# A change to a kernel

A Trainium2 kernel in raw Bass. Each change is traced through the code before it is run; then its result is given, and at the end why.

## The inputs

From the reference program:

~~~python
D_MODEL = 1024
BATCH = 1
SEQ = 256
DEPTH = 2
N_MIXERS = 2
N_A = (DEPTH + N_MIXERS - 1) // N_MIXERS
N_B = DEPTH // N_MIXERS
RWKV_HEAD = 64
RWKV_HEADS = D_MODEL // RWKV_HEAD
D_DECAY_LORA = max(32, int(round(1.8 * D_MODEL ** 0.5 / 32)) * 32)
D_AAA_LORA = max(32, int(round(1.8 * D_MODEL ** 0.5 / 32)) * 32)
D_MV_LORA = max(32, int(round(1.3 * D_MODEL ** 0.5 / 32)) * 32)
D_GATE_LORA = max(32, int(round(0.6 * D_MODEL ** 0.8 / 32)) * 32)
GN_EPS = RWKV_HEAD * 1e-5
ATT_HEADS = 16
ATT_HEAD_DIM = D_MODEL // ATT_HEADS
KV_LATENT = 128
IDX_HEADS = 8
IDX_DIM = 64
TOPK_MAX = 256
TOPK_DIV = 4
Q_BLOCK = 128
DSA_PROJ = ATT_HEADS * ATT_HEAD_DIM + KV_LATENT + IDX_HEADS * IDX_DIM + IDX_DIM + IDX_HEADS
REL_BUCKETS = 32
REL_MAX_DIST = 128
FFN_HIDDEN = -(-8 * D_MODEL // (3 * 256)) * 256
DEEPNORM_ALPHA = (2 * DEPTH) ** 0.25
DEEPNORM_BETA = (8 * DEPTH) ** -0.25
LN_EPS = 1e-5
DEPTH_2 = 4
N_MIXERS_2 = 3
N_FOX_LAYERS = (DEPTH_2 + 2) // 3
def setup_inputs(seed=0):
    out = dict(first_inputs(seed))
    for name, value in second_inputs(seed + 1).items():
        if name != "x":
            out[name + "_2"] = value
    return out
def setup_inputs(seed=0):
    import zlib
    import numpy as np
    out = dict(_drawn_inputs(seed))
    spreads = {}
    factors = {'rwkv_w1': 5.678,
     'rwkv_w2': 6.048,
     'rwkv_a1': 2.706,
     'rwkv_a2': 2.688,
     'rwkv_k_k': 5.525,
     'rwkv_k_a': 3.451,
     'rwkv_lnx_g': 4.338,
     'rwkv_lnx_b': 4.184,
     'dsa_kv_norm': 6.44,
     'fox_q_gain_2': 8.0,
     'fox_k_gain_2': 8.0,
     'gla_o_gain_2': 4.555,
     'gdn_o_gain_2': 5.702}
    for name, (base, spread) in spreads.items():
        noise = np.random.default_rng([zlib.crc32(name.encode()), seed]).standard_normal(out[name].shape)
        drawn = base * np.exp(spread * noise) if base else spread * noise
        out[name] = jnp.asarray(drawn.astype(out[name].dtype))
    for name, factor in factors.items():
        out[name] = (out[name] * factor).astype(out[name].dtype)
    return out
~~~

## The kernel

This version passes the check below. Parts that the changes do not touch are left out, as marked.

~~~python
from contextlib import ExitStack, contextmanager
import numpy as np
import concourse.bass as bass
from concourse import mybir
F32 = mybir.dt.float32
F32R = mybir.dt.float32r
U32 = mybir.dt.uint32
ALU = mybir.AluOpType
ACT = mybir.ActivationFunctionType
AX_X = mybir.AxisListType.X
P = 128
T = 256
# ... lines 13 to 15 left out
COLS = 512
KG = 4
NRAW = 3
NSPL = 3
F = 2816
# ... lines 21 to 58 left out
class Core:
    def __init__(self, nc, a, ctx):
# ... lines 61 to 73 left out
        self.raw = self.fixed("w_raw", [P, NRAW, KG, COLS])
        self.s0 = self.at
        top = end // 128 * 128
        size = NSPL * KG * COLS * 4
        self.lo_at, self.hi_at = top - size, top - 2 * size
        self.htl_at = self.hi_at - 8192
        self.hth_at = self.htl_at - 8192
        self.s1 = self.hth_at
        self.s2 = top
# ... lines 83 to 85 left out
        self.lo_done = ctx.enter_context(nc.semaphore("w_lo_done"))
        self.used = ctx.enter_context(nc.semaphore("w_split_used"))
# ... lines 88 to 91 left out
        self.chunks, self.jobs, self.mod = [], {}, {}
        self.ahead, self.rings = {}, None
# ... lines 94 to 100 left out
    def place(self, name, shape, offset, dt=F32):
        n = int(np.prod(shape[1:])) * 4
        assert offset + n <= 229344, (name, offset, n)
        self.names += 1
        return self.nc.alloc_sbuf_tensor_at(f"{name}_{self.names}", shape, dt, offset=offset)
    def split_rings(self):
        return (self.place("w_hi", [P, NSPL, KG, COLS], self.hi_at, F32R),
                self.place("w_lo", [P, NSPL, KG, COLS], self.lo_at, F32R))
    def act_pair(self, at_hi=None, n=KD):
        hi = self.hth_at if at_hi is None else at_hi
# ... lines 111 to 115 left out
    def plan(self, name, w, blocks, direct=False):
        ktot = w.shape[0] // P
        job = []
        for cols in blocks:
# ... lines 120 to 122 left out
            for k0 in range(0, ktot, KG):
                nk = min(KG, ktot - k0)
                g = len(self.chunks)
                kind = sum(c["direct"] == direct for c in self.chunks)
                self.chunks.append(dict(g=g, slot=g % NRAW, direct=direct, idx=kind, k0=k0, nk=nk,
# ... lines 128 to 130 left out
        self.jobs.setdefault(name, []).extend(job)
    def landed(self, c):
        return 16 * sum(len(d["cols"]) for d in self.chunks[:c["g"] + 1] if d["slot"] == c["slot"])
    def issue(self, sp, upto):
        upto = min(upto, len(self.chunks))
        while self.issued < upto:
# ... lines 137 to 143 left out
            for c0, n in c["cols"]:
                src = c["w"][c["k0"] * P:(c["k0"] + c["nk"]) * P, c0:c0 + n].rearrange("(k p) n -> p k n", p=P)
                sp.dma_start(self.raw[:, c["slot"], 0:c["nk"], at:at + n], src).then_inc(self.wsem[c["slot"]], 16)
# ... lines 147 to 151 left out
    def split_hi(self, act, hi, c):
        s = c["idx"] % NSPL
        act.wait_ge(self.wsem[c["slot"]], self.landed(c))
        if c["idx"] >= NSPL:
            act.wait_ge(self.used, c["idx"] - NSPL + 1)
        self.nc.scalar.copy(hi[:, s, 0:c["nk"], 0:c["width"]],
                            self.raw[:, c["slot"], 0:c["nk"], 0:c["width"]]).then_inc(self.hi_done, 1)
    def split_lo(self, dve, hi, lo, c):
        s = c["idx"] % NSPL
        dve.wait_ge(self.hi_done, c["idx"] + 1)
        if c["idx"] >= NSPL:
            dve.wait_ge(self.used, c["idx"] - NSPL + 1)
        self.nc.vector.tensor_tensor(lo[:, s, 0:c["nk"], 0:c["width"]], self.raw[:, c["slot"], 0:c["nk"], 0:c["width"]],
                                     hi[:, s, 0:c["nk"], 0:c["width"]].bitcast(F32), ALU.subtract).then_inc(self.lo_done, 1)
    def keep_warm(self, n, bank=3, moving=None):
        moving = self.con[:, 0:COLS] if moving is None else moving
        for _ in range(n):
            self.nc.tensor.matmul(self.ps[:, bank, :], self.c("ident"), moving, start=True, stop=True)
    def products(self, c, j, t, hi, lo, xh, xl, out, start, stop):
        nc, s, w, k, tok = self.nc, c["idx"] % NSPL, c["width"], c["k0"] + j, slice(t * P, t * P + P)
        nc.tensor.matmul(out(t)[:, 0:w], xh[:, k, tok], hi[:, s, j, 0:w], start=start, stop=False)
        nc.tensor.matmul(out(t)[:, 0:w], xh[:, k, tok], lo[:, s, j, 0:w], start=False, stop=False)
        return nc.tensor.matmul(out(t)[:, 0:w], xl[:, k, tok], hi[:, s, j, 0:w], start=False, stop=stop)
    def mm_block(self, pe, blk, hi, lo, xh, xl, out, ready=None, stop=True, between=None, inner=None):
        for i, c in enumerate(blk):
            pe.wait_ge(self.lo_done, c["idx"] + 1)
            for t in range(NT):
                if ready is not None:
                    ready(t, c["k0"] + c["nk"])
                for j in range(c["nk"]):
                    r = self.products(c, j, t, hi, lo, xh, xl, out, c is blk[0] and j == 0,
# ... lines 183 to 189 left out
    def mm_tiles(self, pe, blk, hi, lo, xh, xl, out, tail, tile0=None, ready=None, between=None):
        head, tail = blk[:len(blk) - tail], blk[len(blk) - tail:]
        self.mm_block(pe, head, hi, lo, xh, xl, out, ready, stop=False)
        for t in range(NT):
            for i, c in enumerate(tail):
# ... lines 195 to 198 left out
                for j in range(c["nk"]):
                    end = c is tail[-1] and j == c["nk"] - 1
                    r = self.products(c, j, t, hi, lo, xh, xl, out, not head and i == 0 and j == 0, end)
# ... lines 202 to 211 left out
        def sem(what):
            if what not in sems:
                sems[what] = nc.alloc_semaphore(f"{name}_{what}", num=self.numbers.pop(0))
            return sems[what]
# ... lines 216 to 224 left out
        self.eng, self.sem, self.n = eng, sem, 0
# ... lines 226 to 236 left out
class Ada:
    def __init__(self, core, at, items, sums, turn, turn_at=0, depth=2):
        self.core, self.items, self.depth = core, items, depth
# ... lines 240 to 242 left out
        self.part = [core.place("ada_part", [P, COLS], spot) for spot in spots[0:len(items)]]
    def pe_sums(self, pe, sem, n):
        core = self.core
# ... lines 246 to 248 left out
        for c in core.mod[l, b]:
            pe.wait_ge(core.wsem[c["slot"]], core.landed(c))
            for j in range(c["nk"]):
                k = c["k0"] + j
                r = core.nc.tensor.matmul(self.sums[32 * j:32 * j + 32, :], core.condz[:, k, :],
                                          core.raw[:, c["slot"], j, :], start=(k < KG), stop=(k >= KG))
            r.then_inc(core.direct, 1)
    def pe_turn(self, pe, sem, n):
        core = self.core
# ... lines 258 to 263 left out
        core = self.core
# ... lines 265 to 269 left out
    def dve_cols(self, dve, sem):
        core, nb = self.core, COLS // P
        one = lambda b: 0.0 if b // 2 in (SH1, SH2) else 1.0
        dve.wait_ge(sem("ada_turn"), len(self.items))
        n = 0
        while n < len(self.items):
            l, b = self.items[n]
            m = n + 1
            while m < len(self.items) and self.items[m] == (l, b + m - n) and one(b + m - n) == one(b):
                m += 1
            w = nb * (m - n)
            core.nc.vector.scalar_tensor_tensor(core.modc[:, l, nb * b:nb * b + w], self.turned[:, nb * n:nb * n + w], one(b),
                                                core.cols[:, ADA_B + 48 * l + nb * b:ADA_B + 48 * l + nb * b + w],
                                                ALU.add, ALU.add).then_inc(sem("ada_cols"), 1)
            n = m
class AdaRows:
    def __init__(self, core, gate, columns, share, at):
        self.core, self.columns = core, columns
        self.items = [(gate, 2 * GT2), (gate, 2 * GT2 + 1)] + columns
# ... lines 289 to 292 left out
        self.slot = [core.c("buckets"), core.c("gram_mask")]
        if columns:
            self.slot += [core.place("ada_row", [P, COLS], at + 4 * COLS * i)[:, :] for i in range(2)]
# ... lines 296 to 301 left out
    def issue(self, sp, sem, upto):
        core = self.core
# ... lines 304 to 307 left out
        while self.asked < self.count(upto):
            n = self.asked
            (l, b), k, s = self.items[n // KD], n % KD, n % len(self.slot)
            if n >= len(self.slot):
                sp.wait_ge(sem("ada_sum"), n - len(self.slot) + 1)
            sp.dma_start(self.slot[s], core.a["ada_w"][l][k * P:k * P + P, b * COLS:b * COLS + COLS]).then_inc(sem(f"ada_row{s}"), 16)
            self.asked += 1
    def add(self, dve, sem, upto):
        v = self.core.nc.vector
        while self.done < self.count(upto):
            n = self.done
            i, k, s = n // KD, n % KD, n % len(self.slot)
            acc, c = self.part[i], self.core.condz[:, k, 0:1]
            dve.wait_ge(sem(f"ada_row{s}"), 16 * (n // len(self.slot) + 1))
# ... lines 322 to 325 left out
            if k == 0 and i >= 2:
                r = v.tensor_scalar(acc, self.slot[s], c, None, ALU.mult)
            else:
                r = v.scalar_tensor_tensor(acc, self.slot[s], c, acc, ALU.mult, ALU.add)
# ... lines 330 to 339 left out
    def turn(self, pe, sem, lo, hi):
        for m in range(lo, hi):
# ... lines 342 to 346 left out
    def cols(self, dve, sem, lo, hi):
        core = self.core
        dve.wait_ge(sem("ada_turn"), hi)
        for m in range(lo, hi, 2):
# ... lines 351 to 357 left out
def stage_begin(core, items, h):
# ... lines 359 to 362 left out
    ada = Ada(core, core.s0 + 4096, items, 0, 1)
    scale, bias = column(core, 0, SC1), column(core, 0, SH1)
    rest = [c for l, b in items for c in core.mod[l, b]][-2]["g"]
    with core.stage("begin") as (block, sem):
# ... lines 367 to 384 left out
        def _(pe):
# ... lines 386 to 388 left out
            ada.pe_sums(pe, sem, 0)
# ... lines 390 to 394 left out
            for n in range(1, len(items)):
                ada.pe_sums(pe, sem, n)
                ada.pe_turn(pe, sem, n - 1)
            pe.wait_ge(sem("x"), 16)
            for b in range(KD // 2):
# ... lines 400 to 404 left out
                if b == 0:
                    ada.pe_turn(pe, sem, len(items) - 1)
        @block.scalar
        def _(act):
            act.wait_ge(sem("c_turned"), 1)
            nc.scalar.activation(cs[:, :], ps[:, 3, 0:KD], ACT.Sigmoid).then_inc(sem("sig"), 1)
            ada.act_part(act, sem, 0)
# ... lines 412 to 414 left out
            for n in range(1, len(items)):
                ada.act_part(act, sem, n)
# ... lines 417 to 423 left out
        def _(dve):
# ... lines 425 to 429 left out
            ada.dve_cols(dve, sem)
# ... lines 431 to 437 left out
class Splits:
    def __init__(self, core, names, ahead=None):
        self.core = core
        self.hi, self.lo = core.split_rings()
        self.chunks = [c for name in names for blk in core.jobs[name] for c in blk]
        taken = core.ahead.pop(names[0], 0)
        if taken:
            self.hi, self.lo = core.rings
        core.rings = self.hi, self.lo
        if ahead is not None:
            self.chunks += [c for blk in core.jobs[ahead] for c in blk][:2]
            core.ahead[ahead] = 2
# ... lines 450 to 456 left out
    def act(self, act, n):
        while self.done["act"] < min(n, len(self.chunks)):
            self.core.split_hi(act, self.hi, self.chunks[self.done["act"]])
            self.done["act"] += 1
    def dve(self, dve, n):
        while self.done["dve"] < min(n, len(self.chunks)):
            self.core.split_lo(dve, self.hi, self.lo, self.chunks[self.done["dve"]])
# ... lines 464 to 467 left out
class Turned:
    def __init__(self, core, split, src):
        self.core, self.split, self.src = core, split, src
        self.hi, self.lo = core.act_pair()
    def pe(self, pe, sem):
# ... lines 473 to 479 left out
        self.core.keep_warm(3)
# ... lines 481 to 486 left out
    def dve(self, dve, sem):
        for b in range(KD // 2):
# ... lines 489 to 492 left out
            self.core.nc.vector.tensor_tensor(self.lo[:, two, :], halves(self.core.ps[:, 4 + b, :]), self.hi[:, two, :].bitcast(F32),
# ... lines 494 to 498 left out
class Out:
    def __init__(self, core, tag, split, name, src, base=0, gate=None, tmp=None, sums=None):
        self.core, self.tag, self.split, self.src, self.base, self.gate, self.tmp, self.sums = core, tag, split, src, base, gate, tmp, sums
        self.job = core.jobs[name]
# ... lines 503 to 507 left out
    def pe(self, pe, sem, between=None):
        core, s, y = self.core, self.split, self.src
        y.pe(pe, sem)
        core.mm_block(pe, self.job[0], s.hi, s.lo, y.hi, y.lo, lambda t: core.ps[:, self.bank(0, t), :], y.ready(pe, sem), between=y.between(pe, sem))
# ... lines 512 to 514 left out
        elif self.gate:
            cols = column(core, *self.gate)
# ... lines 517 to 521 left out
        core.mm_tiles(pe, self.job[1], s.hi, s.lo, y.hi, y.lo, lambda t: core.ps[:, self.bank(1, t), :], 2, self.s(sem, "tile0"), None, between)
    def act(self, act, sem):
        self.src.act(act, sem)
        self.split.act(act, self.e0 + 3)
        if self.gate:
# ... lines 527 to 538 left out
    def residual(self, dve, sem, n, t):
        core, nc = self.core, self.core.nc
        x, out = core.x[:, t, n * COLS:n * COLS + COLS], core.ps[:, self.bank(n, t), :]
        if not self.gate:
# ... lines 543 to 554 left out
class Norm:
    def __init__(self, core, tag, out, name, at):
        self.core, self.tag, self.out, self.job, self.split = core, tag, out, core.jobs[name], out.split
        self.hi, self.lo = core.act_pair()
# ... lines 559 to 572 left out
        core, nc, ps = self.core, self.core.nc, self.core.ps
# ... lines 574 to 578 left out
    def block(self, pe, sem, between):
        core, s = self.core, self.split
        core.mm_tiles(pe, self.job[0], s.hi, s.lo, self.hi, self.lo, lambda t: core.ps[:, self.out.bank(0, t), :], 2, None,
# ... lines 582 to 590 left out
    def scaled_low(self, dve, sem, scale, t, h):
        dve.wait_ge(self.s(sem, "xhi"), 2 * t + h + 1)
        for j in range(4):
            k, tok = 4 * h + j, slice(t * P, t * P + P)
            r = self.core.nc.vector.scalar_tensor_tensor(self.lo[:, k, tok], self.bank(t, h, j), scale[:, k:k + 1], self.hi[:, k, tok].bitcast(F32),
# ... lines 596 to 621 left out
class Rms(Norm):
# ... lines 623 to 626 left out
    def pe(self, pe, sem):
# ... lines 628 to 638 left out
        if tiled:
            pe.wait_ge(x, NT + 1)
            self.turn(pe, sem, self.core.x, 0)
            self.core.keep_warm(2, self.out.bank(0, 1))
# ... lines 643 to 663 left out
class LnRms(Norm):
    def __init__(self, core, tag, out, name, ln, scale, at, after):
        super().__init__(core, tag, out, name, at + 8192)
        self.ln, self.scale, self.after = ln, scale, after
# ... lines 668 to 674 left out
    def pe(self, pe, sem):
# ... lines 676 to 682 left out
        self.core.keep_warm(2, self.out.bank(0, 1))
# ... lines 684 to 719 left out
class Ln(Norm):
    def __init__(self, core, tag, out, name, ln, mod, at, after=None, sums=None):
        super().__init__(core, tag, out, name, at + 16384)
        self.ln, self.mod, self.after, self.sums = ln, mod, after, sums
# ... lines 724 to 732 left out
    def pe(self, pe, sem):
# ... lines 734 to 746 left out
        else:
            self.core.keep_warm(2, self.out.bank(0, 1))
# ... lines 749 to 758 left out
    def low(self, dve, sem, t, h):
        tok, four = slice(t * P, t * P + P), slice(4 * h, 4 * h + 4)
        dve.wait_ge(self.s(sem, "xhi"), 2 * t + h + 1)
        self.core.nc.vector.tensor_tensor(self.lo[:, four, tok], self.full[:, four, tok], self.hi[:, four, tok].bitcast(F32),
# ... lines 763 to 778 left out
        nc, core = self.core.nc, self.core
# ... lines 780 to 804 left out
        nc, core = self.core.nc, self.core
# ... lines 806 to 818 left out
class Rest:
    def __init__(self, core, norm, dst, side, scaled, silu=None):
        self.core, self.norm, self.dst, self.side, self.scaled, self.silu = core, norm, dst, side, scaled, silu
# ... lines 822 to 827 left out
    def pe(self, pe, sem):
        core, s, x = self.core, self.split, self.norm
        x.pe(pe, sem)
        self.run("pe", 0, pe, sem)
        for n in range(1, len(self.job)):
            if n >= 2:
                pe.wait_ge(sem("taken"), NT * (n - 1))
            core.mm_block(pe, self.job[n], s.hi, s.lo, x.hi, x.lo, lambda t: core.ps[:, self.bank(n, t), :],
# ... lines 836 to 865 left out
class Gated:
    def __init__(self, core, norm, gh, gl, at):
        self.core, self.norm, self.hi, self.lo = core, norm, gh, gl
# ... lines 869 to 882 left out
    def pe(self, pe, sem):
        core, s, x = self.core, self.split, self.norm
        x.pe(pe, sem)
        for n in range(1, self.nb):
            if n >= 2:
                pe.wait_ge(sem("h"), NT * (n - 1))
            core.mm_block(pe, self.job[n], s.hi, s.lo, x.hi, x.lo, lambda t: self.bank(n, t))
# ... lines 890 to 912 left out
    def dve(self, dve, sem):
        nc, at = self.core.nc, self.split.first(self.job[0])
        def low(n):
            dve.wait_ge(sem("ghi"), n + 1)
            nc.vector.tensor_tensor(self.lo[:, 2 * n:2 * n + 2, :], halves(self.core.ps[:, 4 + n % 2, :]),
# ... lines 918 to 934 left out
class Tiles:
    def __init__(self, core, src, banks):
        self.core, self.src, self.banks = core, src, banks
        self.hi, self.lo = core.act_pair()
    def turn(self, pe, sem, t):
        core, nc, ps = self.core, self.core.nc, self.core.ps
# ... lines 941 to 952 left out
    def low(self, dve, sem, t, h):
        dve.wait_ge(sem("y_hi"), 2 * t + h + 1)
        self.core.nc.vector.tensor_tensor(self.four(self.lo, t, h), self.bank(t, h), self.four(self.hi, t, h).bitcast(F32),
                                          ALU.subtract).then_inc(sem("y_lo"), 1)
class OutTiles(Out):
# ... lines 958 to 962 left out
    def part(self, pe, sem, m, t):
        core, s, c, y = self.core, self.split, self.list[m], self.src
# ... lines 965 to 967 left out
        for j in range(KG):
            r = core.products(c, j, t, s.hi, s.lo, y.hi, y.lo, lambda t: core.ps[:, self.bank(m // 2, t), :],
                              m % 2 == 0 and j == 0, m % 2 == 1 and j == KG - 1)
# ... lines 971 to 974 left out
    def pe(self, pe, sem, between=None):
# ... lines 976 to 994 left out
def stage_seam(core, before, name, scale, at, dst, side, silu=None, ahead=None):
    prev, y = before
    split = Splits(core, (prev, name), ahead)
# ... lines 998 to 1030 left out
def stage_ffn(core, l, before, name, dst, side, scale=None, at=None, silu=None, ahead=None, bias=None):
# ... lines 1032 to 1035 left out
    gl = core.place("ffn_gl", [P, F // P, T], core.s0 + 22528, F32R)
    tmp = core.place("gy", [P, D // COLS, NT, COLS], gy)
    split = Splits(core, (prev, f"ffn_in{l}", f"ffn_out{l}", name), ahead)
    lo, hi = split.first(core.jobs[f"ffn_in{l}"][0]), split.last(core.jobs[f"ffn_out{l}"][-1])
    if l == 0:
        columns = [(1, b) for b in range(4)] + [(1, 6), (1, 7)]
        share = {n: 2 for n in range(lo + 4, lo + 22)} | {n: 3 for n in range(lo + 22, lo + 30)} | {n: 2 for n in range(lo + 30, lo + 32)}
    else:
        columns, share = [], {n: 1 for n in range(lo + 4, lo + 20)}
    sums = AdaRows(core, l, columns, share, gy + 8192)
    assert sums.count(hi) == KD * len(sums.items) and (l or sums.end <= core.s1)
    out = Out(core, "y", split, prev, Turned(core, split, y), 0, (l, GT1), tmp)
    ln = Ln(core, "m", out, f"ffn_in{l}", (l, 0), (l, SH2, SC2), lead)
    back = Out(core, "z", split, f"ffn_out{l}", Gated(core, ln, gh, gl, gy), 1, (l, GT2), tmp, sums)
# ... lines 1050 to 1056 left out
    with core.stage(f"{prev}_{name}") as (block, sem):
        def after_lo(dve, n):
            if n == lo + 2:
# ... lines 1060 to 1063 left out
        def _(sp):
# ... lines 1065 to 1067 left out
            for n in range(lo, hi + 1):
# ... lines 1069 to 1100 left out
    core.at_end = True
# ... lines 1102 to 1127 left out
class RwkvMemory:
    def __init__(self, core):
# ... lines 1130 to 1132 left out
        self.free = o + 6 * 8192
# ... lines 1134 to 1137 left out
def stage_rwkv_in(core, m, h, dx, xs, low_w, key):
# ... lines 1139 to 1145 left out
    job = [blk for n in "rkv" for blk in core.jobs[f"rwkv_{n}"]]
# ... lines 1147 to 1149 left out
    hi, lo = core.split_rings()
    xh, xl = core.act_pair()
    part = [slice(q * KG, q * KG + KG) for q in range(2)]
    with core.stage("rwkv_in") as (block, sem):
# ... lines 1154 to 1182 left out
        def _(pe):
            core.keep_warm(12, 3, core.x[:, 0, 0:COLS])
            for n, blk in enumerate(job):
                if n >= 2:
                    pe.wait_ge(sem("taken"), NT * (n - 1))
                ready = (lambda t, k: pe.wait_ge(sem("xlo"), n // 2 * 2 + k // KG)) if n % 2 == 0 else None
                core.mm_block(pe, blk, hi, lo, xh, xl, lambda t: ps[:, 2 * (n % 2) + t, :], ready)
        @block.scalar
        def _(act):
            def operand(i, q):
                act.wait_ge(sem("xs"), KD * i + KG * q + KG)
# ... lines 1194 to 1201 left out
            steps(lambda c: core.split_hi(act, hi, c), taken, operand, lambda i: None, lambda n: None)
        @block.vector
        def _(dve):
# ... lines 1205 to 1229 left out
            steps(lambda c: core.split_lo(dve, hi, lo, c), lambda n: None, operand, mixed, keys)
# ... lines 1231 to 1233 left out
def stage_rwkv_low(core, m, w, xs, low_w, key, at, free, later):
# ... lines 1235 to 1242 left out
    ep, en, scr = (core.place(n, [P, NT, D], free + 8192 * i) for i, n in enumerate(("ep", "en", "scr")))
# ... lines 1244 to 1248 left out
    assert at + 22528 + 8192 <= w["rk_at"]
# ... lines 1250 to 1353 left out
class MidMemory:
    def __init__(self, core, m, w):
        at, top = m.free, w["top"]
        self.gram = core.place("gram", [P, 2 * H64, 2 * P], at)
        at += 32768
        self.turned = core.place("turned", [P, 2 * NT, KD, 2, P], at)
        self.up = core.place("up", [P, 2 * H64, P], at + 8192)
        self.low = core.place("low", [P, 2 * H64, 96], at + 24576)
        self.kgram = core.place("kgram", [P, 8, 2, P], at + 32768)
        at += 40960
        self.state = core.place("state", [P, KD, P], at)
        self.tmp = core.place("outer", [P, 256], at + 4096)
# ... lines 1366 to 1372 stand in the diff
def stage_rwkv_mid(core, m, w, items):
    nc, ps = core.nc, core.ps
    mm = MidMemory(core, m, w)
    gram, turned, kgram, low, up, state = mm.gram, mm.turned, mm.kgram, mm.low, mm.up, mm.state
    Y, rows, bvg, gl = m.r, w["rows"], mm.bvg, m.g
    rhs = (m.a[:, 1, :], m.k[:, 1, :])
    ada = Ada(core, w["ada_at"], items, 6, 7)
    table = BiasTable(core)
    units = [(u // KD, u % KD) for u in range(NT * KD)]
    rounds = [(q // 2, q % 2) for q in range(4)]
    pair_bank = lambda u: 2 + 2 * (u % 2)
    slots = lambda t: slice(1, 3) if t == 0 else slice(0, 4, 3)
    blocks3 = lambda ap: ap.rearrange("p (c s) -> p c s", s=32)[:, 0:3:2, :]
    odd = lambda ap: ap.rearrange("p (c two s) -> p c two s", two=2, s=32)[:, :, 1, :]
    heads8 = lambda b: ps[:, b, :].rearrange("p (i c) -> p i c", c=64)
    half = lambda r_: slice(r_ * COLS, r_ * COLS + COLS)
# ... lines 1389 to 1394 stand in the diff
            table.load(sp, sem)
            for i, n in enumerate(("rwkv_lnx_g", "rwkv_lnx_b")):
                sp.dma_start(rows[:, i, :], core.a[n].broadcast_to([P, D])).then_inc(sem("rows"), 16)
            core.issue_mod(sp, items)
            sp.wait_ge(sem("row_copies"), 16)
        @block.tensor
        def _(pe):
            done = 0
            def more(n):
                nonlocal done
                for _ in range(n):
                    if done < len(items):
                        ada.pe_sums(pe, sem, done)
                    if 1 <= done <= len(items):
                        ada.pe_turn(pe, sem, done - 1)
# ... lines 1410 to 1473 left out
            def xax6(q):
# ... lines 1475 to 1477 left out
                each(q, lambda j: ps[0:64, 2 + 2 * (q % 2), 64 * j:64 * j + 64], lambda th, j: x[64:P, j, :],
                     lambda th, j: up[64:P, th, 64:P], "up6_mm")
            def rhs_state(q):
                r_ = rounds[q][1]
                pe.wait_ge(sem("state"), 2 * r_ + 2)
                for i in range(4):
                    r = nc.tensor.matmul(ps[:, r_, P * i:P * i + P], turned[:, 0, 4 * r_ + i, 0, :], state[:, 4 * r_ + i, :], start=True, stop=True)
                r.then_inc(sem("rhs_mm"), 1)
            def sa(q):
                t, r_ = rounds[q]
                pe.wait_ge(sem("up6"), q + 1)
                if t:
                    pe.wait_ge(sem("rhs"), r_ + 1)
                each(q, lambda j: ps[:, r_, 64 * j:64 * j + 64], lambda th, j: up[:, th, :],
                     lambda th, j: rhs[t][:, r_ * COLS + 64 * j:r_ * COLS + 64 * j + 64], "sa_mm")
            def y(q):
                t, r_ = rounds[q]
                pe.wait_ge(sem("sa"), q + 1)
                for j in range(8):
                    if t and j % 2 == 0:
                        nc.tensor.matmul(ps[:, r_, 64 * j:64 * j + P], turned[:, 0, 4 * r_ + j // 2, 1, :], state[:, 4 * r_ + j // 2, :], start=True, stop=False)
                    r = nc.tensor.matmul(ps[:, r_, 64 * j:64 * j + 64], gram[:, 8 * q + j, P:2 * P], mm.sa[r_][:, 64 * j:64 * j + 64],
                                         start=not t, stop=not t or j % 2 == 1)
                r.then_inc(sem("y_mm"), 1)
            def next_state(q):
                r_ = rounds[q][1]
                pe.wait_ge(sem("y"), q + 1)
                for i in range(4):
                    ch = slice(P * (4 * r_ + i), P * (4 * r_ + i) + P)
                    nc.tensor.matmul(ps[:, r_, i * P:i * P + P], m.k[:, 0, ch], m.v[:, 0, ch], start=True, stop=False)
                    r = nc.tensor.matmul(ps[:, r_, i * P:i * P + P], m.a[:, 0, ch], mm.sa[r_][:, i * P:i * P + P], start=False, stop=True)
# ... lines 1509 to 1537 left out
            core.keep_warm(2)
# ... lines 1539 to 1552 left out
            sa(0)
            sa(1)
# ... lines 1555 to 1559 left out
            ax6(3)
            next_state(0)
            next_state(1)
            xax6(2)
            xax6(3)
            rhs_state(2)
            rhs_state(3)
            sa(2)
            sa(3)
# ... lines 1569 to 1574 stand in the diff
            def more(n):
                nonlocal done
                for _ in range(n):
                    if done < len(items):
                        ada.act_part(act, sem, done)
                    done += 1
            def low_out(q):
                act.wait_ge(sem("up_turned"), q + 1)
                nc.scalar.copy(low[:, 8 * q:8 * q + 8, :], ps[:, 0:2, :].rearrange("p b (i t) -> p (b i) t", t=P)[:, :, 0:96]).then_inc(sem("low"), 1)
            def x5(q):
                act.wait_ge(sem("ax5"), q + 1)
                if q >= 2:
                    act.wait_ge(sem("up6_mm"), q - 1)
# ... lines 1588 to 1592 left out
            def sa(q):
                act.wait_ge(sem("sa_mm"), q + 1)
                nc.scalar.copy(mm.sa[q % 2][:, :], ps[:, q % 2, :]).then_inc(sem("sa"), 1)
            def square(q):
                t, r_ = rounds[q]
                act.wait_ge(sem("centred"), q + 1)
                if q >= 2:
                    act.wait_ge(sem("var"), q - 1)
                nc.scalar.activation(mm.square[:, r_, :], Y[:, t, half(r_)], ACT.Square).then_inc(sem("square"), 1)
# ... lines 1602 to 1607 left out
            for u, (t, p) in enumerate(units):
# ... lines 1609 to 1613 left out
                if u % 4 == 1 and u >= 5:
                    q = u // 4 - 1
                    act.wait_ge(sem("kv"), 4 * q + 4)
                    for i, dst in enumerate((rhs[rounds[q][0]][:, half(q % 2)], Y[:, rounds[q][0], half(q % 2)])):
# ... lines 1618 to 1624 left out
            for i, dst in enumerate((rhs[1][:, half(1)], Y[:, 1, half(1)])):
# ... lines 1626 to 1631 left out
            low_out(3)
            x6(0)
            x6(1)
            x5(2)
            x5(3)
            sa(0)
            sa(1)
            x6(2)
# ... lines 1640 to 1645 stand in the diff
            square(3)
            more(len(items) - done)
        @block.gpsimd
        def _(pool):
            for i in range(4):
                nc.gpsimd.memset(gram[:, 8 * i:8 * i + 8, :], 0.0).then_inc(sem("zero"), 1)
            table.store(pool, sem)
            pool.wait_ge(sem("bonus"), 2)
# ... lines 1654 to 1668 left out
            nc.gpsimd.tensor_tensor(gl[:, :, :], gl[:, :, :], bc_out(rows[:, 0, :], NT), ALU.mult).then_inc(sem("gl"), 1)
            for q in range(4):
                pool.wait_ge(sem("var"), q + 1)
                nc.gpsimd.tensor_tensor(var(q), var(q), core.c("mhalf")[:, 0:8], ALU.pow).then_inc(sem("rstd"), 1)
        @block.vector
        def _(dve):
# ... lines 1675 to 1716 left out
            def level6(q):
                dve.wait_ge(sem("up6_mm"), q + 1)
                v.tensor_copy(up[0:64, 8 * q:8 * q + 8, 64:P], heads8(2 + 2 * (q % 2))[0:64, :, :]).then_inc(sem("up6"), 1)
            def y(q):
                t, r_ = rounds[q]
# ... lines 1722 to 1724 left out
                v.tensor_tensor(Y[:, t, half(r_)], Y[:, t, half(r_)], ps[:, r_, :], ALU.add).then_inc(sem("y"), 1)
            def next_state(r_):
                dve.wait_ge(sem("state_mm"), r_ + 1)
                dve.wait_ge(sem("across_e"), 1)
                for i in range(2):
                    ch = slice(64 * i, 64 * i + 64)
                    v.tensor_tensor(state[ch, 4 * r_:4 * r_ + 4, 64 * i:64 * i + 64],
                                    ps[ch, r_, :].rearrange("p (q i) -> p q i", i=P)[:, :, 64 * i:64 * i + 64],
                                    bc_in(w["across"][ch, 4 * r_:4 * r_ + 4], 64), ALU.mult).then_inc(sem("state"), 1)
            def right(r_):
                dve.wait_ge(sem("rhs_mm"), r_ + 1)
                v.tensor_tensor(rhs[1][:, half(r_)], rhs[1][:, half(r_)], ps[:, r_, :], ALU.add).then_inc(sem("rhs"), 1)
            def centre(q):
                t, r_ = rounds[q]
                dve.wait_ge(sem("y"), q + 1)
                yh = by_head(Y[:, t, half(r_)])
                v.reduce_sum(mean(q), yh, axis=AX_X).then_inc(sem("mean"), 1)
                dve.wait_ge(sem("mean"), q + 1)
                v.scalar_tensor_tensor(yh, bc_in(mean(q), 64), -1.0 / 64, yh, ALU.mult, ALU.add).then_inc(sem("centred"), 1)
            def variance(q):
                dve.wait_ge(sem("square"), q + 1)
# ... lines 1746 to 1762 stand in the diff
            level6(0)
            level6(1)
            level5(2)
            level5(3)
            y(0)
            y(1)
            centre(0)
            centre(1)
            dve.wait_ge(sem("state_zero"), 1)
            next_state(0)
            next_state(1)
            level6(2)
            level6(3)
            right(0)
# ... lines 1777 to 1793 stand in the diff
    dx = core.place("dx", [P, KD, T], m.free + 8192)
    xs = core.place("xs", [P, KD, T], m.free + 16384)
    low_at = m.free + 24576
    low_w = (core.place("w1", [P, KD, 64], low_at), core.place("a1", [P, KD, 64], low_at + 2048),
             core.place("g1", [P, KD, 160], low_at + 4096))
    low_at += 4096 + 5120
    key = (core.place("key", [P, NT, D], low_at), core.place("key_st", [P, 64], low_at + 8192 + 4096), core.place("k_a", [P, D], low_at + 8192))
    assert low_at + 8192 + 4096 + 256 <= core.s1
    stage_begin(core, first, h)
# ... lines 1803 to 1808 left out
    w["top"] = at = core.s2 - 20992
# ... lines 1810 to 1813 left out
    w["rows_at"], w["ada_at"], w["rk_at"] = at, w["top"] - 4096, w["top"] - 4096 - 8192
    put("rows", [P, 3, D])
    w["rk"] = core.place("rk", [P, NT, D], w["rk_at"])
    stage_rwkv_low(core, m, w, xs, low_w, key, core.s1, m.free, later[0])
    stage_rwkv_mid(core, m, w, later)
    return "rwkv_out", m.r
# ... lines 1820 to 1828 left out
        self.core = core
# ... lines 1830 to 1849 left out
def pick(link, core, w, t):
    nc, nk = core.nc, P * (t + 1)
    score, work, top, sel = w["score"], w["work"], w["top"], w["sel"]
    for i in range(TOPK // 8):
        frm = score[:, t, 0:nk] if i == 0 else work[:, t, 0:nk]
        link(nc.vector.max(top[:, t, :], frm))
        link(nc.vector.match_replace(work[:, t, 0:nk], top[:, t, :], frm, TAKEN))
    link(nc.vector.tensor_scalar(sel[:, t, 0:nk], work[:, t, 0:nk], -2.0e38, NEG, ALU.is_gt, ALU.mult))
    link(nc.vector.tensor_tensor(sel[:, t, 0:nk], sel[:, t, 0:nk], core.c(f"causal{t}")[:, 0:nk], ALU.add))
def score_sums(dve, link, core, w, t, ready):
    nk = P * (t + 1)
    for h in range(IH):
        ready(h)
        other = core.c(f"causal{t}")[:, 0:nk] if h == 0 else w["score"][:, t, 0:nk]
        slot, at = (h % 2, h // 2 * nk) if t == 0 else ((2 + h // 4 * 2) % 4 + h % 2, h % 4 // 2 * nk)
        frm = w["relu"][:, slot, at:at + nk]
# ... lines 1866 to 1972 left out
def stage_dsa_attend(core, w, items):
# ... lines 1974 to 1977 left out
    ada = Ada(core, w["ada_at"], items, 5, 7, T, len(items))
# ... lines 1979 to 1982 left out
    with core.stage("dsa_attend") as (block, sem):
# ... lines 1984 to 2040 left out
        def _(pe):
            ada.pe_sums(pe, sem, 0)
            heads_in(pe)
            keys(pe)
            ada.pe_sums(pe, sem, 1)
            values_in(pe)
            logits(pe, 0)
            for n, (t, g) in enumerate(units):
                if n + 1 < len(units):
                    logits(pe, n + 1)
                if n in (0, 2):
                    ada.pe_sums(pe, sem, 2 + n // 2)
# ... lines 2053 to 2063 left out
                if n == 4:
                    pe.wait_ge(sem("o"), 3)
                    for i in range(len(items)):
                        ada.pe_turn(pe, sem, i)
# ... lines 2068 to 2079 left out
        def _(dve):
            def top(n):
# ... lines 2082 to 2104 left out
            top(0)
            for n, (t, g) in enumerate(units):
                if n + 1 < len(units):
                    top(n + 1)
# ... lines 2109 to 2114 left out
                if n == 4:
                    ada.dve_cols(dve, sem)
            scaled(len(units) - 1)
        @block.scalar
        def _(act):
# ... lines 2120 to 2127 left out
            ada.act_part(act, sem, 0)
# ... lines 2129 to 2138 left out
            ada.act_part(act, sem, 1)
# ... lines 2140 to 2143 left out
            for n in range(len(units)):
                if n + 1 < len(units):
                    exps(n + 1)
                if n in (0, 2):
                    ada.act_part(act, sem, 2 + n // 2)
def dsa(core, later, before):
# ... lines 2150 to 2158 left out
    for name, shape in (("st", [P, 8]), ("wi", [P, NT, IH]), ("top", [P, NT, 8]), ("ckv", [P, NT, LAT]), ("kvn", [P, LAT]),
# ... lines 2160 to 2162 left out
    assert at <= lead
# ... lines 2164 to 2169 left out
    assert at <= core.s1
# ... lines 2171 to 2179 left out
    assert at <= lead + 24832 + 12288
# ... lines 2181 to 2184 left out
    assert at + 2048 <= lead + 24832 + 20480
# ... lines 2186 to 2188 left out
    assert at <= core.s1 + 16384
# ... lines 2190 to 2193 left out
def fox_sides(core, w, i):
# ... lines 2195 to 2268 left out
    def _(pool, sem):
# ... lines 2270 to 2279 left out
        nc.gpsimd.tensor_tensor(w["gate0"][:, :, :], w["gate1"][:, :, 0:P], bc_out(core.c("causal0")[:, 0:P], FH), ALU.add).then_inc(sem("gate"), 1)
        nc.gpsimd.tensor_tensor(w["gate1"][:, :, P:T], w["gate1"][:, :, P:T], bc_out(core.c("causal1")[:, P:T], FH), ALU.add).then_inc(sem("gate"), 1)
# ... lines 2282 to 2317 left out
class FoxMix(Mixer):
    def __init__(self, core, w):
        self.core, self.w = core, w
# ... lines 2321 to 2337 left out
        core, t = self.core, self.units[n][0]
# ... lines 2339 to 2400 left out
    def dve(self, dve, sem, split):
        nc, w = self.core.nc, self.w
        lg, mx, sm, o = w["lg"], w["mx"], w["sm"], w["o"]
        def top(n):
            t, g = self.units[n]
            dve.wait_ge(sem("logits"), n + 1)
            for j in range(4):
                nc.vector.tensor_tensor_reduce(out=lg[:, n, j, 0:P * (t + 1)], in0=self.cell(n, j), in1=w[f"gate{t}"][:, 4 * g + j, :],
# ... lines 2409 to 2424 left out
        for n in range(4):
            top(n)
# ... lines 2427 to 2438 left out
def fox(core, layer, i, before):
# ... lines 2440 to 2459 left out
    assert at + SOURCE_BYTES <= core.s1
# ... lines 2461 to 2466 left out
    assert at <= core.s1
# ... lines 2468 to 2471 left out
def gla_sides(core, w, i):
    nc, a, ps = core.nc, core.a, core.ps
    q, k, gl, la, tmp = w["q"], w["k"], w["gl"], w["la"], w["tmp"]
# ... lines 2475 to 2497 left out
    def _(pe, sem):
        pe.wait_ge(sem("taken"), NT)
        for t in range(NT):
            r = nc.tensor.transpose(ps[0:16, 4, t * P:t * P + P], gl[:, t, :], core.c("ident"))
# ... lines 2502 to 2508 left out
    def _(pe, sem):
        pe.wait_ge(sem("glt"), 1)
        pe.wait_ge(sem("up"), 32)
        for t in range(NT):
            nc.tensor.matmul(ps[:, 5 + t, :], glt[0:33, t * P:t * P + P], up[0:33, :], start=True, stop=True).then_inc(sem("gate"), 1)
    @on("dve", 2)
    def _(dve, sem):
        for t in range(NT):
            dve.wait_ge(sem("gate"), t + 1)
# ... lines 2518 to 2574 left out
class GlaMix(Mixer):
    def __init__(self, core, w):
        self.core, self.w = core, w
# ... lines 2578 to 2586 left out
    def pe(self, pe, sem, out):
# ... lines 2588 to 2602 left out
        self.core.keep_warm(4, 6)
# ... lines 2604 to 2666 left out
def gla(core, layer, i, before):
# ... lines 2668 to 2677 left out
    for name, n in (("gl", 16), ("q", COLS), ("k", COLS), ("v", D), ("z", D)):
# ... lines 2679 to 2687 left out
    assert at + SOURCE_BYTES <= core.s1
# ... lines 2689 to 2693 left out
    assert at <= core.s1
# ... lines 2695 to 2700 left out
def gdn_sides(core, w, i):
# ... lines 2702 to 2766 left out
        before = side.get((eng, n))
# ... lines 2768 to 2805 left out
    def gate(dve, sem):
        v = nc.vector
        dve.wait_ge(sem("e"), 2)
        dve.wait_ge(sem("a"), 3)
        v.tensor_tensor(sc[:, 2, :, :], sc[:, 2, :, :], sc[:, 1, :, :], ALU.add).then_inc(sem("a"), 1)
        dve.wait_ge(sem("ea"), 1)
        dve.wait_ge(sem("a"), 4)
        v.scalar_tensor_tensor(g[:, :, :], sc[:, 2, :, :], -1.0, bc_out(vec[:, 0, :], NT), ALU.mult, ALU.mult).then_inc(sem("g"), 1)
        dve.wait_ge(sem("beta"), 1)
        v.tensor_scalar(w["nbeta"][:, :, :], w["beta"][:, :, :], -1.0, None, ALU.mult).then_inc(sem("nbeta"), 1)
# ... lines 2816 to 2819 left out
            nc.tensor.matmul(ps[:, 7, 16 + 8 * t:24 + 8 * t], core.c("after"), g[:, t, :], start=True, stop=True)
# ... lines 2821 to 2887 left out
    also("dve", 1, gate)
    before = side["pe", 2]
# ... lines 2890 to 2900 left out
class GdnMemory:
    def __init__(self, core, at):
# ... lines 2903 to 2911 left out
        assert at + VH * (T + 3) * 4 <= core.s1 - 16384
# ... lines 2913 to 2916 left out
        assert at <= core.s1
# ... lines 2918 to 2921 left out
        assert at <= core.hi_at
        at = core.lo_at
# ... lines 2924 to 2927 left out
        assert at <= core.lo_at + 2 * 8192
        at = core.lo_at + 2 * 8192
        self.low4 = put("low4", [P, NT * VH, P])
        assert at <= core.s2
class GdnMix(Mixer):
    def __init__(self, core, w, at):
        self.core, self.w, self.mm = core, w, GdnMemory(core, at)
        self.y = Tiles(core, w["o"], (0, 4))
    def pe(self, pe, sem, out):
        core, nc, ps, w, mm = self.core, self.core.nc, self.core.ps, self.w, self.mm
# ... lines 2938 to 3006 left out
        def xax6(q):
# ... lines 3008 to 3010 left out
            each(q, lambda h: ps[0:64, 2 + 2 * q, 64 * h:64 * h + 64], lambda th, h: low[0:64, th, 0:64], lambda th, h: x[0:64, h, :], "up6_mm")
# ... lines 3012 to 3061 left out
        core.keep_warm(4, 5)
# ... lines 3063 to 3098 left out
    def act(self, act, sem, split):
        core, nc, ps, w, mm = self.core, self.core.nc, self.core.ps, self.w, self.mm
        heads = lambda x: x.rearrange("p (h j) -> p h j", j=P)
        half = lambda c: slice(c * COLS, c * COLS + COLS)
# ... lines 3103 to 3149 left out
        def squares(t):
            for c in range(2):
                act.wait_ge(sem("g_o" if t else "g_o_mm"), c + 1)
                src = w["o"][:, 1, half(c)] if t else ps[:, 4 + c, :]
                nc.scalar.activation(w["sq"][:, t, half(c)], src, ACT.Square).then_inc(sem("g_sq"), 1)
# ... lines 3155 to 3177 left out
    def dve(self, dve, sem, split):
        core, nc, ps, w, mm = self.core, self.core.nc, self.core.ps, self.w, self.mm
        heads = lambda x: x.rearrange("p (h j) -> p h j", j=P)
        half = lambda c: slice(c * COLS, c * COLS + COLS)
# ... lines 3182 to 3241 left out
        def gated(t):
            dve.wait_ge(sem("g_rstd"), t + 1)
            dve.wait_ge(sem("g_gz"), t + 1)
            for c in range(2):
                for h in range(4 * c, 4 * c + 4):
                    cols = slice(h * P, h * P + P)
                    src = o[:, 1, cols] if t else ps[:, 4 + c, (h % 4) * P:(h % 4) * P + P]
                    r = v.scalar_tensor_tensor(o[:, t, cols], src, st[:, 16 + 8 * t + h:17 + 8 * t + h], z[:, t, cols], ALU.mult, ALU.mult)
                r.then_inc(sem("g_y"), 1)
# ... lines 3251 to 3272 left out
        gated(0)
        dve.wait_ge(sem("g_qs"), 2)
        for c in range(2):
            dve.wait_ge(sem("g_o_mm"), c + 3)
            v.tensor_tensor(heads(o[:, 1, half(c)]), heads(ps[:, 2 + c, :]), mm.qs[:, 4 * c:4 * c + 4, :], ALU.add).then_inc(sem("g_o"), 1)
# ... lines 3278 to 3280 left out
        gated(1)
# ... lines 3282 to 3284 left out
        core, nc, ps, w, mm = self.core, self.core.nc, self.core.ps, self.w, self.mm
# ... lines 3286 to 3309 left out
def gdn(core, layer, i, before):
# ... lines 3311 to 3335 left out
    assert at + SOURCE_BYTES <= core.s1
    scale = core.cols[:, NORM_W + layer * KD:NORM_W + layer * KD + KD]
    w["diag"] = core.place("diag", [P, VH, 4, P], core.s1 - 16384)
    assert at + SOURCE_BYTES <= core.s1 - 16384
# ... lines 3340 to 3351 left out
def plan_mod(core, items):
    for l, b in items:
        core.plan(f"ada{l}", core.a["ada_w"][l], [(b * COLS, COLS)], direct=True)
        core.mod[l, b] = core.jobs[f"ada{l}"][-1]
def plan_weights(core, first, later, last):
# ... lines 3357 to 3365 left out
    core.plan("rwkv_out", a["rwkv_w_out"][0], blocks(D))
# ... lines 3367 to 3378 left out
        core = Core(nc, a, ctx)
# ... lines 3380 to 3382 left out
        before = rwkv(core, first, later)
        before = dsa(core, last, before)
# ... lines 3385 to 3412 left out
~~~

## The check

Each version is built for the chip and then run in the instruction-level simulator with its race detector on. The run must end, and the outputs must be finite and agree with the reference within bounds. A version can fail by a data race, a semaphore race, a deadlock, NaN or inf, wrong values, a read of memory that it has not written, or a refusal by the build. The simulator fills memory that was never written with NaN and refuses most reads of bytes that still belong to an earlier tile. The race detector takes semaphore waits and drains, with what follows from them, as order. Queue order serves between TensorE's matmuls and transposes, except in the row-tile case below; on another engine it does not order a compute instruction's write after an earlier compute instruction's read, whatever the distance. It also counts as data races, when nothing orders them, two engines on one PSUM bank and 32-partition quadrant, reads included; two matmuls from different row tiles of one tiling mode into one bank and quadrant; and two Pool instructions in which different Q7 cores both read or both write the same 16 partitions, the cores being counted from each operand's start partition. A wait on an engine's compute instruction covers its earlier compute instructions. Most reads of SBUF or PSUM bytes last written under another tensor's name are refused, padding included.

## Change 1, to the kernel above

~~~diff
--- before.py
+++ after.py
@@ -1366,7 +1366,9 @@
         assert at + 4096 + 1024 <= w["rk_at"] and w["ada_at"] + 4096 <= top
         self.lt = core.place("lt", [P, 32, 32], top)
         self.x = [core.place("inv_x", [P, 8, 64], top + 2048 * g) for g in range(2)]
-        self.sa = [core.place("sa", [P, COLS], top + 4096 + 2048 * g) for g in range(2)]
+        slot = KG * COLS * 4
+        self.sa = [core.place("sa", [P, COLS], spot) for spot in (core.hi_at + slot, core.lo_at + slot)]
+        assert core.hi_at + slot + 2048 <= m.free + 32768 + 40960 and core.lo_at + slot + 2048 <= top + 8192
         self.inv = core.place("inv", [P, 32, 32], w["rows_at"] + 8192)
         self.bvg = w["rk"]
         self.square = core.place("square", [P, 2, COLS], w["rows_at"] + 8192)
@@ -1389,6 +1391,9 @@
     by_head = lambda x: x.rearrange("p (h j) -> p h j", j=64)
     mean = lambda q: w["st"][:, 8 * q:8 * q + 8]
     var = lambda q: w["st"][:, 32 + 8 * q:40 + 8 * q]
+    hi, lo = core.rings = core.split_rings()
+    core.ahead["rwkv_out"] = 1
+    ahead = core.jobs["rwkv_out"][0][0]
     with core.stage("rwkv_mid") as (block, sem):
         @block.sync
         def _(sp):
@@ -1569,6 +1574,9 @@
             y(2)
             y(3)
             more(len(items) + 1 - done)
+            core.keep_warm(5, 4)
+            pe.wait_ge(sem("var"), 3)
+            core.keep_warm(4, 4)
         @block.scalar
         def _(act):
             done = 0
@@ -1640,6 +1648,8 @@
             x6(3)
             square(0)
             square(1)
+            act.wait_ge(sem("up6_mm"), 4)
+            core.split_hi(act, hi, ahead)
             sa(2)
             sa(3)
             square(2)
@@ -1746,17 +1756,20 @@
                 v.reduce_sum(var(q), by_head(mm.square[:, q % 2, :]), axis=AX_X).then_inc(sem("var_sum"), 1)
                 dve.wait_ge(sem("var_sum"), q + 1)
                 v.tensor_scalar(var(q), var(q), 1.0 / 64, GN_EPS, ALU.mult, ALU.add).then_inc(sem("var"), 1)
+            def gate(q):
+                t, r_ = rounds[q]
+                out = Y[:, t, half(r_)]
+                if q == 0:
+                    dve.wait_ge(sem("gl"), 1)
+                dve.wait_ge(sem("square"), q + 1)
+                v.tensor_tensor(out, out, gl[:, t, half(r_)], ALU.mult).then_inc(sem("gated"), 1)
             def gated(q):
                 t, r_ = rounds[q]
                 out = Y[:, t, half(r_)]
                 dve.wait_ge(sem("rstd"), q + 1)
-                dve.wait_ge(sem("square"), q + 1)
+                dve.wait_ge(sem("gated"), q + 1)
                 v.tensor_tensor(by_head(out), by_head(out), bc_in(var(q), 64), ALU.mult).then_inc(sem("out"), 1)
-                if q == 0:
-                    dve.wait_ge(sem("gl"), 1)
-                dve.wait_ge(sem("out"), 3 * q + 1)
-                v.tensor_tensor(out, out, gl[:, t, half(r_)], ALU.mult).then_inc(sem("out"), 1)
-                dve.wait_ge(sem("out"), 3 * q + 2)
+                dve.wait_ge(sem("out"), 2 * q + 1)
                 v.tensor_tensor(out, out, bvg[:, t, half(r_)], ALU.add).then_inc(sem("out"), 1)
             level5(0)
             level5(1)
@@ -1777,17 +1790,22 @@
             right(1)
             variance(0)
             variance(1)
+            core.split_lo(dve, hi, lo, ahead)
+            gate(0)
+            gate(1)
             gated(0)
+            gated(1)
+            ada.dve_cols(dve, sem)
             y(2)
             centre(2)
             y(3)
             centre(3)
-            gated(1)
             variance(2)
             variance(3)
+            gate(2)
+            gate(3)
             gated(2)
             gated(3)
-            ada.dve_cols(dve, sem)
 def rwkv(core, first, later):
     m = RwkvMemory(core)
     h = core.place("h", [P, KD, T], m.free)
~~~

### Trace

1. The diff in order.
 - MidMemory: `mm.sa` moves from `top + 4096/6144` to `hi_at + 8192` and `lo_at + 8192`.
 - Mid setup: `core.rings` is placed, `core.ahead["rwkv_out"] = 1`, and `ahead` is the first rwkv_out chunk.
 - PE: `keep_warm` on bank 4, a wait on `var` 3, `keep_warm` again.
 - ACT: a wait on `up6_mm` 4, then `split_hi`, between `square(1)` and `sa(2)`.
 - DVE closures: `gate` is split out of `gated`, with new semaphore `gated`; `out` now rises twice per q.
 - DVE order: `split_lo` and the gates are added, and `gated(1)` and `dve_cols` move ahead of `y(2)`.

2. Addresses. A ring is 3*4*512*4 = 24576 bytes and a slot is 8192. `lo_at = s2 - 24576` and `w["top"] = s2 - 20992`, so `lo_at = top - 3584` and `hi_at = top - 28160`. Lo slot 0 covers top-3584 to top+4608. `sa[1]` covers top+4608 to top+6656, inside the old `sa` range. Hi slot 0 covers top-28160 to top-19968, and `sa[0]` covers top-19968 to top-17920. The two asserts bound E = m.free+73728: the new one gives E >= top-17920, and the old one (`at + 4096 + 1024 <= rk_at`, with rk_at = top-12288) gives E <= top-17408. `state` starts at E, so `sa[0]` stops at or before it. `rk` spans top-12288 to top-4096, clear of both rings.

3. Which ring slot does the chunk take? The r, k and v weights give 2 column blocks times 2 chunks each, 12 in all. If they are the only earlier non-direct chunks, as the printed stages suggest, idx is 12 and the slot is 0. The waits are then `used >= 10` (12 rkv chunks are spent) and `hi_done >= 13`. Slot 0 touches neither `sa`.

4. What lies under hi slot 0? Relative to m.free+32768, hi slot 0 starts between 30208 and 30720 and ends by 38912. It meets the tail of `turned` (0 to 32768), `low` (24576 to 36864) and `kgram` (32768 to 40960). The later printed uses of `turned` are `turned[:, 0, ...]`, bytes 0 to 8192. `up` ends at 24576. The `low` readers belong to the inverse levels, which end with `xax6(3)`, and the ACT line `act.wait_ge(sem("up6_mm"), 4)` follows that fourth increment. The wait covers PE's earlier instructions. ACT's own `low_out` writes are ordered through the PE reads that waited for them. `kgram` accesses are not printed. `low` overlaps half of it, so that half is already dead when `low` is written; the remainder rests on hidden lines.

5. What lies under lo slot 0? `lt` and `inv_x` occupy top to top+4096, and `ada_part` lies from top-4096 upward. PE reads `x` in `xax6`. `split_lo` waits for `hi_done` 13, which ACT gives after `up6_mm` 4, so these reads are over. ACT's `x6(3)` write precedes on the same chain.

6. Is `ada_part` finished before `split_lo`? `pe_turn` reads it and `act_part` writes it. If the last `pe_turn` ran only in `more(len(items) + 1 - done)` after `y(3)`, DVE would overwrite bytes PE still reads. If an `act_part` remained for ACT's tail `more`, `dve_cols` (now before `y(2)`) would wait for `ada_turn`, while ACT's `square(2)` needs `centred` 3 from behind it: a deadlock. The counts depend on the earlier `more` calls, in omitted lines. The final calls have the form of a remainder, which may be zero. From `low_out(3)` to `square(3)` on ACT, and from `ax6(3)` to `y(3)` on PE, no `more` stands, so any completed work lies in the long pair and inverse phases. Nothing printed shows a leftover.

7. Can the weights land? SP runs `core.issue_mod(sp, items)` before it waits for `row_copies`. The body of `issue_mod` is omitted. `issue` caps `upto` with `min(upto, len(self.chunks))`, which suits a look-ahead past the named chunks. The raw slot is freed by the modulation chunk three before, so again the sums must be done early. No printed line contradicts that.

8. DVE and ACT progress. ACT's `square(0)` and `square(1)` need `centred` 1 and 2, earlier on DVE. `split_hi` needs `up6_mm` 4, and `xax6(3)` on PE does not need `sa(2)`. DVE then reaches `split_lo`, and `gate(0)` waits for `gl` and `square` 1. `gated(0)` and `gated(1)` wait for `rstd` 1 and 2, which Pool gives after `var` 1 and 2, already made. PE's `y(2)` and `y(3)` need only ACT's `sa`, so PE reaches its final `more` without DVE's `y(2)`. If the parts are done, `dve_cols` passes. No cycle appears in the printed lines.

9. Gate arithmetic. The old order was (Y*rstd*gl)+bvg; the new order is (Y*gl*rstd)+bvg. `gate` increments `gated`, and `gated(q)` waits for q+1: 1, 2, 3, 4 in that order. `out` gives 2q+1 after the multiply, so q=0 waits for 1, q=1 for 3, q=3 for 7, each only reachable after its own multiply. The `square` wait moved with the first write of Y, so ACT's read stays protected. The `gl` wait still precedes every gl and bvg use.

10. Squares. `square(2)` overwrites half 0 after `var` 1 and `square(3)` overwrites half 1 after `var` 2; unchanged. `variance(2)` follows `centre(3)` and meets `square` 3.

11. Bank 4 under `keep_warm(5, 4)`. Its last readers were DVE `level6(3)` and ACT's x steps. PE's `sa(3)` waits for `up6` 4, after `level6(3)`, and `xax6(3)` depended on the ACT reads. That wait also orders the 64-row matmuls in bank 4 before the full-array ones. Ada uses banks 6 and 7. `var` 3 comes from `variance(2)`, which needs nothing after PE's wait.

12. Handover. `Splits` pops `ahead["rwkv_out"]` = 1 and takes `core.rings`, the same tensor names, so slot 0 is read under the name that wrote it. The omitted lines must start `done` at `taken`; the existing value 2 suggests a general count. The ACT copy to F32R and the DVE subtract are forms already used, all in SBUF.

13. Weighing. The riskiest access is `split_lo` over `ada_part`, closed only if the last turn precedes `xax6(3)`; the next is `split_hi` over `low`, closed by the `up6_mm` 4 wait. No printed line produces a failure, so the forecast is a pass, with the early completion of the Ada items as the main doubt.

Verdict before the run: it passes the check (chance of passing: 72 in 100).

### Result

The version passed the check. It also gave the right result on a Trainium2 chip.

## Why change 1 passed

A near version failed with a data race:

~~~text
RaceCondition: Single-core race (core 0)
WRITE(w_lo_56_1061) without proper synchronization with prior op WRITE(sa_49_1054) which is Activation instruction #130, but this WRITE is only synchronized with Activation instructions through #129.
Prior Instruction I-1974 : ACT TensorCopy wait:S[rwkv_mid_sa_mm]>=3 out=[dt.float32@sa_49_1054_set:[[512, 128], [1, 512]]] in=[dt.float32@ps_set:[[4096, 128], [1, 512]]]  update:S[rwkv_mid_sa]++1
[cut]
~~~

From that version to this one:

~~~diff
--- before.py
+++ after.py
@@ -1367,5 +1367,7 @@
         self.lt = core.place("lt", [P, 32, 32], top)
         self.x = [core.place("inv_x", [P, 8, 64], top + 2048 * g) for g in range(2)]
-        self.sa = [core.place("sa", [P, COLS], top + 4096 + 2048 * g) for g in range(2)]
+        slot = KG * COLS * 4
+        self.sa = [core.place("sa", [P, COLS], spot) for spot in (core.hi_at + slot, core.lo_at + slot)]
+        assert core.hi_at + slot + 2048 <= m.free + 32768 + 40960 and core.lo_at + slot + 2048 <= top + 8192
         self.inv = core.place("inv", [P, 32, 32], w["rows_at"] + 8192)
         self.bvg = w["rk"]
~~~

The place most easily broken is lo ring slot 0, which `split_lo` now writes while `mm.sa` is still in use. With `lo_at = top - 3584` and 8192 bytes per slot, it ends at top+4608. The old `sa[0]` began at top+4096, so 512 bytes were shared.

`spot in (core.hi_at + slot, core.lo_at + slot)` starts `sa[1]` exactly at top+4608 and puts `sa[0]` at top-19968, just past hi slot 0.

The near version kept the old address. Its message names the DVE write of `w_lo` against the ACT copy waiting `sa_mm>=3`, which is `sa(2)` writing `sa[0]`. ACT issues `split_hi` just before `sa(2)`. `split_lo` waits for `hi_done`, so it is ordered only through instruction #129, likely that `split_hi`; `sa(2)` is #130. The message shows the deciding rule: a wait on a compute instruction covers it and that engine's earlier compute instructions, not the next one.

The other overlays have their own order. `act.wait_ge(sem("up6_mm"), 4)` precedes the hi write over the tail of `low`, and through `hi_done` it also orders `split_lo` after PE's reads of `inv_x`. This version passed in the simulator and on a chip.

The trace in hindsight. Steps 2 and 3 decided it: their addresses put both `sa` tiles outside slot 0, though they never state the 512 bytes lost at the old place.

Step 2, "clear of both rings": the hi ring spans top-28160 to top-3584 and contains `rk`; of its slots only slot 0 is clear of it, while the lo ring, which starts at top-3584, is clear throughout.

Step 13, "closed only if the last turn precedes xax6(3)": `right(1)` waits `rhs_mm` 2 before `split_lo`, so a turn before `rhs_state(3)` is covered too.

Step 4 omits that the new `sa[0]` lies over the end of `kgram`.

Steps 3, 4, 5, 6, 7 and 12 rest partly on left-out lines: chunk order, `kgram` readers, Ada spots and counts, `issue_mod`, `Splits`. The pass settles these doubts.

To carry over. When work of a later stage is moved forward into memory of the current one, compute the byte ends against every tile still read or written afterwards, and where they overlap check that the semaphore waited on is raised by the last such access or by a later compute instruction of its engine, or behind a wait or drain that covers the access, not by the instruction just before it.
